# A change to a kernel

A Trainium2 kernel in raw Bass. Each change is traced through the code before it is run; then its result is given, and at the end why.

## The inputs

From the reference program:

~~~python
D_MODEL = 2048
BATCH = 1
SEQ = 512
DEPTH = 1
D_MIX = D_MODEL
NSA_HEADS = 8
NSA_KV_HEADS = 2
NSA_GROUP = NSA_HEADS // NSA_KV_HEADS
NSA_HEAD_DIM = 128
NSA_WIDTH = NSA_HEADS * NSA_HEAD_DIM
NSA_KV_WIDTH = NSA_KV_HEADS * NSA_HEAD_DIM
CMP_BLOCK = 32
CMP_STRIDE = 16
SLC_BLOCK = 64
SLC_TOP_N = 16
WINDOW = 512
SLC_QBLK = 64
WIN_QBLK = 128
RWKV_WIDTH = D_MIX - NSA_WIDTH
RWKV_HEAD_DIM = 64
RWKV_HEADS = RWKV_WIDTH // RWKV_HEAD_DIM
DECAY_LORA = 64
AAA_LORA = 64
SHIFT_COLS = 3 * RWKV_WIDTH + DECAY_LORA + AAA_LORA
NUM_BUCKETS = 32
MAX_DISTANCE = 1024
NORM_EPS = 1e-6
RWKV_GN_EPS = 64e-5
COL_Q = NSA_WIDTH
COL_KV = 6 * NSA_KV_WIDTH
COL_GATE = 3 * NSA_HEADS
COL_ZA = NSA_WIDTH
COL_ZB = RWKV_WIDTH
IN_COLS = COL_Q + COL_KV + COL_GATE + COL_ZA + SHIFT_COLS + COL_ZB
DEPTH_2 = 2
CHUNK = 64
Q_BLOCK = 128
N_MIXERS = 2
EPS = 1e-6
A_HEADS = 16
A_NOPE = 128
A_ROPE = 64
A_QK = A_NOPE + A_ROPE
A_V = 128
A_Q_LORA = 512
A_KV_LORA = 512
A_WIDTH = A_HEADS * A_V
def setup_inputs(seed=0):
    out = dict(first_inputs(seed))
    for name, value in second_inputs(seed + 1).items():
        if name != "x":
            out[name + "_2"] = value
    return out
def setup_inputs(seed=0):
    import zlib
    import numpy as np
    out = dict(_drawn_inputs(seed))
    spreads = {}
    factors = {'cmp_pos_k': 8.0,
     'rwkv_ln_b': 3.672,
     'a_norm_2': 8.0,
     'a_q_norm_2': 8.0,
     'a_kv_norm_2': 8.0,
     'a_q_gain_2': 8.0,
     'a_k_gain_2': 8.0,
     'b_norm_2': 4.89,
     'b_q_gain_2': 8.0,
     'b_k_gain_2': 8.0,
     'b_lambda_q2_2': 36.07,
     'b_lambda_k2_2': 9.693,
     'b_subln_2': 178.058,
     'b_lambda_q1_2': 2.824,
     'b_lambda_k1_2': 5.071}
    for name, (base, spread) in spreads.items():
        noise = np.random.default_rng([zlib.crc32(name.encode()), seed]).standard_normal(out[name].shape)
        drawn = base * np.exp(spread * noise) if base else spread * noise
        out[name] = __import__('jax').numpy.asarray(drawn.astype(out[name].dtype))
    for name, factor in factors.items():
        out[name] = (out[name] * factor).astype(out[name].dtype)
    return out
~~~

## The kernel

This version passes the check below. Parts that the changes do not touch are left out, as marked.

~~~python
from contextlib import ExitStack, contextmanager
import numpy as np
import concourse.bass as bass
from concourse import mybir
F32 = mybir.dt.float32
F32R = mybir.dt.float32r
I32 = mybir.dt.int32
ALU = mybir.AluOpType
ACT = mybir.ActivationFunctionType
AX = mybir.AxisListType.X
P = 128
T = 512
# ... lines 13 to 32 left out
NGATE = 24
AH, AV = 16, 128
# ... lines 35 to 37 left out
BH = 8
# ... lines 39 to 47 left out
    at, out = 0, {}
# ... lines 49 to 52 left out
def constants():
# ... lines 54 to 57 left out
        at, w = cols[name]
# ... lines 59 to 63 left out
    swap = np.zeros((P, P))
# ... lines 65 to 100 left out
    for base, rows in ((0, ROWS0), (P, ROWS1)):
        at = base
# ... lines 103 to 118 left out
def aligned(nc):
    return (nc.sbuf_base + 31) // 32 * 32
class Kernel:
    def __init__(self, nc, ctx, dram):
        self.nc, self.ctx, self.d = nc, ctx, dram
        cc, nconst = const_cols()
        at = [aligned(nc)]
# ... lines 126 to 134 left out
        at.append(aligned(nc))
# ... lines 136 to 148 stand in the diff
        self.MIXD = [nc.dram_tensor(f"mixed_scratch_{x}", [KT, P, T], F32).ap() for x in ("hi", "lo")]
# ... lines 150 to 166 left out
    def sb(self, name, shape, dt=F32):
        return self.ctx.enter_context(self.nc.sbuf_tensor(name, shape, dt))
    def sem(self, name):
        if self.scoped is None:
            return self.ctx.enter_context(self.nc.semaphore(name))
        self.scoped.append(self.nc.alloc_semaphore(name=name))
# ... lines 173 to 181 left out
        at, n = self.cc[name]
        return self.C[:, at + a:at + (n if b is None else b)]
    def prm(self, name, i=0):
        return self.PRM[:, bass.ds(i + PC[name], 1)]
    def arena(self, *sizes):
        at, out = 0, []
# ... lines 188 to 194 left out
def f32(ap):
    return ap.bitcast(F32)
# ... lines 197 to 203 left out
        at = 0
# ... lines 205 to 220 left out
def start(k, st, res_out):
    nc, d, B, C = k.nc, k.d, k.PSB, k.c
    _, xa, tm, dg, ra, cols = k.arena(8 * T, TB * D, 4 * T, TB * P, 2 * P, 16)
    X = xa.rearrange("p (b n) -> p b n", n=D)
    TM = [tm[:, j * T:(j + 1) * T] for j in range(4)]
    DG = dg.rearrange("p (b t) -> p b t", t=P)
    rows = ra.rearrange("p (b n) -> p b n", n=P)
# ... lines 228 to 250 left out
    with nc.Block() as block:
# ... lines 252 to 292 left out
                nc.tensor.matmul(RSB[:, b * P:(b + 1) * P], C("ones"), DG[:, b, :], start=True, stop=True).then_inc(spread, 1)
# ... lines 294 to 306 left out
        def _(act):
            A = nc.scalar.activation
            def copy(n):
                b, g = by_act[n]
                to, frm = block_of(b, g)
                act.wait_ge(turned, 4 * b + g + 1)
                A(to, frm, ACT.Copy).then_inc(a_copied, 1)
# ... lines 314 to 342 left out
            def scale(c):
                if c >= 4:
                    if c % 2:
                        dve.wait_ge(low_v, c // 2 - 1)
                    else:
                        dve.wait_ge(low_p, c // 2 - 1)
                V.scalar_tensor_tensor(out=TM[c % 4], in0=k.RES[:, c, :], scalar=k.prm("pre_g", c), in1=RSB[:, :], op0=ALU.mult, op1=ALU.mult).then_inc(scaled, 1)
# ... lines 350 to 384 left out
    def add(self, w, c0, k0, nk, width=P):
# ... lines 386 to 389 left out
        self.units.append((parts, nk, sum(width for _, width in parts), self.filled[n % 4]))
# ... lines 391 to 397 left out
        _, nk, width, _ = self.units[n]
# ... lines 399 to 404 left out
        at = 0
# ... lines 406 to 408 left out
    def split_high(self, act, n):
        if n >= len(self.units):
            return
        act.wait_ge(self.s_in[n % 4], self.units[n][3])
        if n >= 4:
            self.used(act, n - 4)
        self.nc.scalar.activation(self.shaped(self.high, n), self.shaped(self.raw, n), ACT.Copy).then_inc(self.s_high, 1)
# ... lines 416 to 420 left out
    def matmuls(self, pe, n, bank, xh, xl, k0, start, stop, part=None):
        _, nk, width, _ = self.units[n]
        if part != 1:
            pe.wait_ge(self.s_low, n + 1)
        mm = self.nc.tensor.matmul
# ... lines 426 to 436 left out
        mm = self.nc.tensor.matmul
# ... lines 438 to 451 left out
        mm = self.nc.tensor.matmul
# ... lines 453 to 459 left out
    def tokens(self, pe, n, bank, blocks, xh, xl, k0, start=True, stop=True):
        _, nk, width, _ = self.units[n]
        pe.wait_ge(self.s_low, n + 1)
        mm = self.nc.tensor.matmul
# ... lines 464 to 491 left out
        for _, _, c0 in order[0:2]:
# ... lines 493 to 499 left out
        self.at = [0, 0, at]
        self.flat = [k.STG[:, :, :].rearrange("p a t -> p (a t)"), k.RES[:, :, :].rearrange("p a t -> p (a t)"), k.AR]
        self.size = [2 * T, KT * T, ARENA]
    def take(self, n):
        for j in range(3):
            if self.at[j] + n <= self.size[j]:
                self.at[j] += n
                return self.flat[j][:, self.at[j] - n:self.at[j]]
        assert False, (n, self.at)
    def tiles(self, n, t=T):
        return self.take(n * t).rearrange("p (a t) -> p a t", t=t)
# ... lines 511 to 514 left out
def nsa(k, st, tiles, ntile, res_out):
    nc, d = k.nc, k.d
    B, C = k.PSB, k.c
# ... lines 518 to 522 left out
    VTF = room.take(4 * TB * HD)
    VT = VTF.rearrange("p (r g b d) -> p r g b d", r=2, g=NKV, b=TB)
    FB = VTF[:, 0:T + P]
# ... lines 526 to 528 left out
    Z, EV, S = room.tiles(2), room.tiles(2), room.tiles(3)
    PTC, TM = room.take(T), room.take(T)
# ... lines 531 to 780 left out
            def copy(n):
                br, tb = br_tb(n)
                act.wait_ge(s_tr, n + 1)
                if n % 4 == 0 and n >= NI:
                    act.wait_ge(s_pv, n // 4 - 2)
                if br == 2:
                    w = wid(n)
                    A(PTC[0:w, tb * P:(tb + 1) * P], B[2 + n % 2][0:w, 0:P], ACT.Copy).then_inc(s_pt, 1)
                else:
                    A(PT[br][:, 0:tb + 1, tb * P:(tb + 1) * P], B[2 + n % 2][:, 0:(tb + 1) * P].rearrange("p (b t) -> p b t", t=P), ACT.Copy).then_inc(s_pt, 1)
# ... lines 791 to 910 left out
            def scale(n):
                h, (br, tb), w, j = n // NI, br_tb(n), wid(n), n % 3
                dve.wait_ge(s_exp, n + 1)
                TS(MX[:, 12 + j:13 + j], MX[:, 8 + j:9 + j], 1e-30, None, ALU.max).then_inc(s_sum, 1)
                dve.wait_ge(s_sum, n + 1)
                V.reciprocal(MX[:, 16 + j:17 + j], MX[:, 12 + j:13 + j]).then_inc(s_rec, 1)
                dve.wait_ge(s_rec, n + 1)
                gc = (1, 2, 0)[br] * NH + h
                TTn(MX[:, 20 + j:21 + j], MX[:, 16 + j:17 + j], G[:, tb, gc:gc + 1], ALU.mult).then_inc(s_gate, 1)
                dve.wait_ge(s_gate, n + 1)
                TS(S[:, j, 0:w], S[:, j, 0:w], MX[:, 20 + j:21 + j], None, ALU.mult).then_inc(s_p, 1)
            def output(h):
                dve.wait_ge(s_pv, 3 * h + 3)
                dve.wait_ge(evac_d, where[ZA0 + h] + 1)
                if h:
                    dve.wait_ge(s_xl, h)
                TTn(TM, B[4 + h % 2][:, :], Z[:, h % 2, :], ALU.mult).then_inc(s_out, 1)
# ... lines 928 to 967 left out
    def wait(self, eng, i, *steps):
        for s in steps if i >= 0 else ():
            e, name = s.split(".")
            eng.wait_ge(self.sem[e], i * self.n[e] + self.order[e][name])
    def did(self, instruction, e, name):
        assert self.order[e][name] == self.next[e] % self.n[e] + 1, (e, name, self.next[e] % self.n[e])
        self.next[e] += 1
        instruction.then_inc(self.sem[e], 1)
def rwkv(k, st, tiles, first, OU):
    nc, d = k.nc, k.d
    room = Room(k, 8 * T)
    take = room.take
# ... lines 980 to 985 left out
    AR = k.STG
# ... lines 987 to 997 left out
    SQ = take(T)
# ... lines 999 to 1008 left out
    NL = len(LEVELS)
    C, B = k.c, k.PSB
    DECAY = -float(np.exp(-0.5))
    HC = NCH // 2
    heads, halves, levels = range(2), range(2), range(1, NL)
    A_, B_, K_, V_ = 1, 2, 3, 4
    N = Marks(k, "rwkvp",
              pe=["zw", "za", "ss", "rk", "tV", "tB", "tK", "tA", "bs"],
              act=["sgw", "sqk", "sga", "root", "rb", "ew", "ewi", "ewp", "am", "tokV", "tokB", "tokK", "tokA"],
              dve=["z0", "dr", "mr", "dk", "mk", "dv", "mv", "nmax", "nrec", "scan", "lp", "kn", "ba", "bt", "kp", "kt", "at", "rt", "bo", "wc", "bon"])
    G = Marks(k, "rwkvg", pe=["g0", "g1", "g2", "g3", "lm"], dve=["gb0", "gb1", "gb2", "gb3", "t0a", "tt0a", "t0b"])
    S = Marks(k, "rwkvs",
              pool=[f"lot{l}" for l in levels],
              pe=[f"{x}{h}{l}" for l in levels[:-1] for x in "xt" for h in halves] + ["uv"] + [f"{x}{h}{NL - 1}" for x in "xt" for h in halves] + ["pt0", "pt1", "gt0", "h0", "gt1", "h1", "q", "y"] + [f"s{c}" for c in range(1, NCH - 1)] + ["yf"],
              act=[f"xc{h}{l}" for l in levels for h in halves] + ["uvc", "ptc0", "ptc1"],
              dve=[f"ta{h}{l}" for l in levels for h in halves] + ["gti", "hb", "qt"] + [f"su{c}" for c in range(1, NCH - 1)])
# ... lines 1025 to 1049 left out
    def blk(b):
        return slice(b * P, (b + 1) * P)
    def rows(e):
        return slice(64 * e, 64 * e + 64)
# ... lines 1054 to 1418 left out
            def root(i):
                N.wait(act, i, "dve.nmax")
                N.did(A(RQ[:, 1, :, :], RQ[:, 0, :, :], ACT.Sqrt), "act", "root")
# ... lines 1422 to 1441 left out
            def out_squares(i):
                E.wait(act, i, "pe.cen")
                E.wait(act, i - 1, "pe.vt")
                if 1 <= i <= NPAIR - KEPT:
                    act.wait_ge(o_spill, 32 * i)
                E.did(A(SQ, B[7][:, :], ACT.Square), "act", "sqy")
                E.did(A(Y, B[7][:, :], ACT.Copy), "act", "yc")
# ... lines 1449 to 1780 left out
class Angles:
# ... lines 1782 to 1784 left out
        self.PF, self.CF, self.ANG, self.KF = t[0:4]
# ... lines 1786 to 1789 left out
        self.DM, self.COS, self.SIN = k.angles()
# ... lines 1791 to 1801 left out
        V = self.k.nc.vector
# ... lines 1803 to 1812 left out
    def turns(self, dve, shift):
        V, ANG, KF, KI = self.k.nc.vector, self.ANG, self.KF, self.KI
# ... lines 1815 to 1826 left out
    def wrap(self, dve, out):
        V, ANG, KF = self.k.nc.vector, self.ANG, self.KF
# ... lines 1829 to 1843 left out
def mixed_out(k, st, OU, angles):
    nc = k.nc
    Y = k.AR[:, 8 * T:24 * T].rearrange("p (c t) -> p c t", t=T)
    SQ, ACC = k.STG, k.AR[:, 30 * T:31 * T]
# ... lines 1848 to 1935 left out
def latent_units(st, w, wq, wkv, w_out):
    KU, QRU, QNU, VU, OU, AU = {}, {}, {}, {}, {}, {}
# ... lines 1938 to 1943 left out
    NP = AH // 2
# ... lines 1945 to 1961 left out
        QRU[i] = q_unit(i, AV, 64)
        QNU[i] = q_unit(i, 0, AV)
# ... lines 1964 to 1968 left out
def latent(k, st, units, res_out):
    nc, d = k.nc, k.d
    B, C = k.PSB, k.c
    heads, steps, halves = range(2), range(TB), range(2)
    NP = AH // 2
# ... lines 1974 to 1976 left out
    def take(n, w=0):
        o[w] += n
        assert o[w] <= ends[w], (w, o)
# ... lines 1980 to 1987 stand in the diff
    PT = XB[:, 0:4, :].rearrange("p a t -> p (a t)").rearrange("p (e b q) -> p e b q", e=2, b=TB)
    VT = XB[:, 4:6, :].rearrange("p a t -> p (a t)").rearrange("p (b n) -> p b n", b=TB)
    HI = XB[:, 6:8, :]
    KPR, RSA = (k.AR[:, n * T:(n + 1) * T] for n in (30, 31))
    RM, RS, RQ = take(24, 1), take(16, 1), [take(8, 1), take(8, 1)]
# ... lines 1993 to 1999 stand in the diff
    XO = {1: (k.XHT[8:], k.XLT[8:]), 0: (CH_, CL)}
    RT = [COS, SIN] + [DM[:, b, :] for b in range(TB)]
    SQO, ACC = k.STG, KPR
    NHI = [k.XHT[c] for c in range(8)] + [k.XLT[c] for c in range(8)]
    NLO = [k.ARR[:, c, :] for c in range(KT)]
    SB, TBK, OB, FB, MB = B[0:2], B[2:4], B[4], B[5:7], B[7]
    OBK = (MB, FB[0], FB[1])
    AU, KU, QRU, QNU, VU, OU = units
# ... lines 2008 to 2016 stand in the diff
    for i in range(NP):
        st.by[KU[i]] = lambda eng, i=i: N.wait(eng, i, "pe.k1")
        st.by[QRU[i]] = lambda eng, i=i: N.wait(eng, i, "pe.qr")
        st.by[QNU[i]] = lambda eng, i=i: N.wait(eng, i, "pe.qn1")
        st.by[VU[i]] = lambda eng, i=i: V_.wait(eng, i, "pe.b")
    O = Marks(k, "mlao", pe=["v0", "v1"], dve=["o0", "o1", "lo"], act=["hi"])
    kp_q, kp_s, kp_m, kp_c, gk = (k.sem("kpe_" + x) for x in ("square", "step", "mul", "sums", "gains"))
    a_evac, a_sig, a_sq, a_sum, a_mean, a_root, a_rec, a_norm, a_hi, a_lo = (k.sem("lat_" + x) for x in (
# ... lines 2025 to 2035 left out
    def rows(e):
        return slice(64 * e, 64 * e + 64)
    def blk(b):
        return slice(b * P, (b + 1) * P)
# ... lines 2040 to 2046 left out
    with nc.Block() as block:
# ... lines 2048 to 2121 left out
        def _(pe):
            mm = nc.tensor.matmul
# ... lines 2124 to 2130 stand in the diff
                N.did(st.features(pe, KU[i], FB[e][:, :], e * P, CH_, CL, 4), "pe", f"k{e}")
# ... lines 2132 to 2135 left out
            def key_sums(i, e):
                N.wait(pe, i, f"act.sk{e}")
                if e == 0:
                    N.wait(pe, i - 1, "dve.meanq")
# ... lines 2140 to 2149 left out
            def rotary(i):
                N.wait(pe, i, "dve.kr0")
# ... lines 2152 to 2164 stand in the diff
            def query_sums(i, e):
                N.wait(pe, i, f"act.sq{e}")
                last = sums(SQ[:, e, :], (2 + e) * TB)
                if e:
                    N.did(last, "pe", "qns")
            def value(i, j):
# ... lines 2171 to 2190 stand in the diff
                    R.wait(pe, i, f"dve.p{u}{e}")
# ... lines 2192 to 2241 left out
            def mean_square(c):
                pe.wait_ge(a_sq, c + 1)
                mm(SB[c // 4][:, :], C("ones"), SQ[:, c % 3, :], start=(c % 4 == 0), stop=(c % 4 == 3)).then_inc(a_sum, 1)
# ... lines 2245 to 2249 left out
            def rotary_key_swap():
                pe.wait_ge(kp_s, 1)
                mm(FB[0][:, :], C("swap"), KPR, start=True, stop=True).then_inc(kp_m, 1)
            after = {t: [lambda t=t: mean_square(t - 2)] for t in range(2, 10)}
            after.update({10: [rotary_key], 11: [rotary_key_swap], 13: [lambda: key(0, 0), lambda: key(0, 1)], 14: [lambda: key_sums(0, 0), lambda: key_sums(0, 1)],
                          15: [lambda: key_factors(0, 0), lambda: key_factors(0, 1), lambda: rotary(0), lambda: query(0, 0)],
                          16: [lambda: swap(0), lambda: query(0, 1), lambda: rotary_sums(0)], 17: [lambda: query_sums(0, 0), lambda: query_sums(0, 1)],
                          AT - 1: [lambda: scores(0, 0)]})
            first_tiles()
            for t in range(2, AT):
                tile(t)
                for f in after.get(t, ()):
                    f()
            for i in range(NP):
# ... lines 2264 to 2283 left out
                if more:
                    for e in heads:
                        key_factors(q, e)
# ... lines 2287 to 2306 stand in the diff
            out_unit(0, 0, 0)
            values(NP - 1, 1)
            for n in (1, 2):
                out_unit(n, 0, 0)
# ... lines 2311 to 2315 left out
            S.wait(pe, NP - 1, "dve.b31")
# ... lines 2317 to 2319 left out
        def _(act):
            A = nc.scalar.activation
# ... lines 2322 to 2335 stand in the diff
                N.did(A(RS[:, at:at + 2 * TB], RM[:, at:at + 2 * TB], ACT.Sqrt), "act", "root" + x)
# ... lines 2337 to 2346 left out
            def copy(i, u):
                if u == 0:
                    O.wait(act, i - 1, "pe.v1")
                if u == 2:
                    O.wait(act, i, "pe.v0")
                for e in heads:
                    R.wait(act, i, f"pe.t{u}{e}")
                    R.did(A(PT[:, e, :, blk(u % 2)], TBK[e][:, :].rearrange("p (b t) -> p b t", t=P), ACT.Copy), "act", f"c{u}{e}")
# ... lines 2355 to 2383 left out
            def rotary_key_square():
                act.wait_ge(a_evac, KPE_TILE + 1)
                act.wait_ge(a_sum, 8)
                A(SQ[:, 2, :], KPR, ACT.Square).then_inc(kp_q, 1)
            def square_and_high(n):
                act.wait_ge(h_add, n + 1)
                A(k.XHT[n], k.RES[:, n, :], ACT.Copy, scale=k.prm("a_norm", n)).then_inc(h_hi, 1)
                if n >= 2:
                    act.wait_ge(h_stat, n - 1)
# ... lines 2393 to 2400 stand in the diff
                    for h in halves:
# ... lines 2402 to 2418 left out
            for i in range(NP):
# ... lines 2420 to 2436 left out
                copy(i, 1)
                value_copy(i, 1)
# ... lines 2439 to 2454 stand in the diff
            last = UT + 4 * NP + 3
            for n in range(KT):
# ... lines 2457 to 2462 left out
                A(SQO[:, n % 2, :], RT[n % 6], ACT.Square).then_inc(o_sq, 1)
# ... lines 2464 to 2469 stand in the diff
                    nc.gpsimd.tensor_copy(ACC, SQO[:, 0, :]).then_inc(o_acc, 1)
# ... lines 2471 to 2474 left out
        def _(dve):
            V = nc.vector
            TTn, STT, TS = V.tensor_tensor, V.scalar_tensor_tensor, V.tensor_scalar
            def do(name, ins):
# ... lines 2479 to 2490 stand in the diff
                do("meank", STT(out=RM[:, 0:2 * TB].rearrange("p (e b) -> p e b", e=2), in0=MB[:, 0:2 * TB].rearrange("p (e b) -> p e b", e=2), scalar=1.0 / QK, in1=kpc, op0=ALU.mult, op1=ALU.add))
            def key_diagonals(i):
                N.wait(dve, i, "act.rootk")
                do("reck", V.reciprocal(RS[:, 0:2 * TB], RS[:, 0:2 * TB]))
                N.wait(dve, i, "dve.reck")
                for e in heads:
# ... lines 2497 to 2518 stand in the diff
                N.wait(dve, i, "dve.meanr")
                do("meanq", STT(out=RM[:, 2 * TB:4 * TB].rearrange("p (e b) -> p e b", e=2), in0=MB[:, 2 * TB:4 * TB].rearrange("p (e b) -> p e b", e=2), scalar=1.0 / QK, in1=RM[:, 4 * TB:6 * TB].rearrange("p (b e) -> p e b", e=2), op0=ALU.mult, op1=ALU.add))
                N.wait(dve, i, "act.rootq")
                do("recq", V.reciprocal(RS[:, 2 * TB:4 * TB], RS[:, 2 * TB:4 * TB]))
                N.wait(dve, i, "dve.recq")
                do("rq", TS(RQ[i % 2], RS[:, 2 * TB:4 * TB], QK ** -0.5, None, ALU.mult))
            def bias(i, u):
                S.wait(dve, i, f"pe.s{u}")
                N.wait(dve, i, "dve.rq")
# ... lines 2528 to 2538 left out
            def scale(i, u):
                for e in heads:
                    j = 2 * (u % 2) + e
                    x = S_[:, u % 2, e, :]
                    S.wait(dve, i, f"act.x{u}{e}")
                    R.did(V.reciprocal(MX[:, 8 + j:9 + j], MX[:, 4 + j:5 + j]), "dve", f"r{u}{e}")
                    R.wait(dve, i, f"dve.r{u}{e}")
                    R.did(TS(x, x, MX[:, 8 + j:9 + j], None, ALU.mult), "dve", f"p{u}{e}")
            def output(i, j):
                O.wait(dve, i, f"pe.v{j}")
                if j == 0:
                    dve.wait_ge(z_in[i % 2], 16 * (i // 2) + 16)
                z = Z[i % 2][:, :, half(j)]
                O.did(TTn(z, OB[:, :].rearrange("p (e q) -> p e q", e=2), z, ALU.mult), "dve", f"o{j}")
# ... lines 2553 to 2653 left out
            for i in range(NP):
# ... lines 2655 to 2679 left out
                    low(i - 1)
# ... lines 2681 to 2695 stand in the diff
            for n in range(KT):
# ... lines 2697 to 2719 left out
def layer3(k, st, units, carry):
    nc, d = k.nc, k.d
    B, C = k.PSB, k.c
    HALF = range(2)
    NS = 2 * TB
    XH, XL, ACC = carry
# ... lines 2726 to 2731 left out
    def take(n, w=0):
        o[w] += n
        assert o[w] <= ends[w], (w, o)
        return flat[w][:, o[w] - n:o[w]]
    def tiles(n, w=0):
        return take(n * T, w).rearrange("p (a t) -> p a t", t=T)
    QF, KF = tiles(2, 3), tiles(2, 3)
    QNH, QNL, KNH, KNL = ([k.RESR[:, 4 + 2 * n + c, :] for c in HALF] for n in range(4))
    OUTS = tiles(8, 3)
    S_ = take(4 * T, 3).rearrange("p (j c t) -> p j c t", c=2, t=T)
    TM = k.EXT[:, 0:2, :]
# ... lines 2743 to 2746 left out
        return x.rearrange("p (b n) -> p b n", b=2)
# ... lines 2748 to 2753 stand in the diff
    PQF, CQF = take(TB, 2), take(TB, 2)
    PQI, CQI = take(TB, 2).bitcast(I32), take(TB, 2).bitcast(I32)
    RC = take(TB, 2)
    SG = k.STG
    PI, CI = PT[:, 0, :].bitcast(I32), PT[:, 1, :].bitcast(I32)
    PF, CF, ANG = PT[:, 2, :], PT[:, 3, :], TM[:, 0, :]
# ... lines 2760 to 2762 left out
    FB, SB, TBK, OB, MB = B[0:2], B[2:4], B[4], B[5:7], B[7]
# ... lines 2764 to 2768 left out
    p_scores, p_turned, p_values, p_osq, p_qsum, p_ksum, p_rk, p_v, p_lam, p_ot = (s("d_pe_" + x) for x in (
        "scores", "turned", "values", "out_sums", "q_sums", "k_sums", "key_factors", "v_tokens", "lambda", "out_turned"))
    v_bias, v_max, v_nmax, v_rec, v_pa, v_prob, v_evac, v_rqr, v_rqx, v_dg, v_key, v_osr, v_o, v_oz, v_lo, v_lam, v_gate, v_rs = (s("d_dve_" + x) for x in (
        "biased", "max", "scaled_max", "recips", "first", "probs", "evacuated", "q_recip", "q_factor", "diag", "keys", "out_recip", "out", "out_gated", "out_low", "lambda", "gated", "norm"))
    a_kroot, a_exp, a_pt, a_sq, a_root, a_rs, a_sig, a_os, a_oroot, a_hi, a_lam, a_oc = (s("d_act_" + x) for x in (
        "key_roots", "exps", "pt", "squares", "roots", "norm", "sigmoid", "out_squares", "out_root", "out_high", "lambda", "out_copied"))
# ... lines 2775 to 2780 stand in the diff
    def blk(b):
        return slice(b * P, (b + 1) * P)
# ... lines 2783 to 2795 left out
    with nc.Block() as block:
# ... lines 2797 to 2840 left out
        def _(pe):
# ... lines 2842 to 2880 left out
            def out_sums(b):
                if b + 1 < BH:
                    pe.wait_ge(a_root, b + 2)
# ... lines 2884 to 2891 stand in the diff
                    last = mm(MB[:, :], C("ones"), TM[:, j, :], start=(j == 0), stop=(j == 1))
                last.then_inc(p_osq, 1)
            def sums(p, n, x0, done):
                pe.wait_ge(a_sq, 4 * p + 2 * n + 2)
# ... lines 2896 to 2899 left out
                for c in HALF:
                    for b in range(TB):
                        at = n * NS + c * TB + b
                        last = mm(MB[:, at:at + 1], SQ[:, c, blk(b)], C("ones", 0, 1), start=True, stop=True)
                last.then_inc(done, 1)
# ... lines 2905 to 2913 stand in the diff
                        pe.wait_ge(v_evac, evacs(p, 2 + c))
                    last = st.tokens(pe, U0 + 16 * p + 8 + u, FB[c], (2 * c, 2 * c + 1), XH, XL, 4 * u, u == 0, u == 3)
# ... lines 2916 to 2919 left out
            def row_norm():
                mm(OB[0][:, :], C("ones"), ACC, start=True, stop=True).then_inc(p_rs, 1)
# ... lines 2922 to 3012 left out
                    out_turned(n - 1)
# ... lines 3014 to 3022 stand in the diff
            def exps(a, u):
                g = nth(a, u)
                for c in HALF:
# ... lines 3026 to 3028 left out
                    Ac(x, x, ACT.Exp, scale=slope(a), bias=MX[:, 6 + j:7 + j], accum_out=MX[:, 12 + j:13 + j]).then_inc(a_exp, 1)
            def copy(a, u):
                act.wait_ge(p_turned, nth(a, u) + 1)
                if u == 0 and a:
                    act.wait_ge(p_values, 2 * a)
                if a == 0 and u == 0:
                    act.wait_ge(pos_s, NPOS)
                Ac(PTH[:, :, blk(u)], TBK[:, :].rearrange("p (b t) -> p b t", t=P), ACT.Copy).then_inc(a_pt, 1)
            def square(p, i):
# ... lines 3038 to 3042 left out
# ... lines 3043 to 3048 stand in the diff
                for c in HALF:
                    act.wait_ge(v_evac, evacs(p, c))
                    Ac(QNH[c], QF[:, c, :], ACT.Copy).then_inc(a_qhi, 1)
            def key_high(p):
                if p:
                    act.wait_ge(p_scores, NS * p)
                for c in HALF:
                    act.wait_ge(v_key, 2 * p + c + 1)
                    Ac(KNH[c], KF[:, c, :], ACT.Copy).then_inc(a_khi, 1)
            def root(p):
                act.wait_ge(p_qsum, p + 1)
                if p:
                    act.wait_ge(v_rqx, p)
                Ac(RQM[:, 0:NS], MB[:, 0:NS], ACT.Sqrt, scale=1.0 / HD, bias=LM[:, 6:7]).then_inc(a_root, 1)
                for c in HALF:
                    act.wait_ge(p_rk, 2 * p + c + 1)
                    Ac(SQ[:, c, :], OB[c][:, :], ACT.Sqrt, scale=1.0 / HD, bias=LM[:, 6:7]).then_inc(a_kroot, 1)
# ... lines 3066 to 3070 left out
            def out_squares(b, halves=HALF):
                for j in halves:
                    act.wait_ge(p_values, 2 * b + j + 1)
                    if b:
                        act.wait_ge(v_lo, 2 * b)
                    Ac(TM[:, j, :], ob(b)[j][:, :], ACT.Square).then_inc(a_os, 1)
# ... lines 3077 to 3098 left out
            for p in range(BH):
# ... lines 3100 to 3128 left out
                if a >= 0:
# ... lines 3130 to 3135 stand in the diff
                    high(b)
# ... lines 3137 to 3184 left out
        def _(dve):
            V = nc.vector
            TTn, STT, TS = V.tensor_tensor, V.scalar_tensor_tensor, V.tensor_scalar
# ... lines 3188 to 3197 left out
            def distances():
                npos = [0]
                def do(ins):
                    npos[0] += 1
                    ins.then_inc(pos_s, 1)
                    dve.wait_ge(pos_s, npos[0])
# ... lines 3204 to 3303 left out
            def output(b):
                dve.wait_ge(a_oroot, b + 1)
                V.reciprocal(RS, RS).then_inc(v_osr, 1)
                dve.wait_ge(v_osr, b + 1)
                dve.wait_ge(v_gate, 2 * b + 2)
                for j in HALF:
                    STT(out=TM[:, j, :], in0=ob(b)[j][:, :], scalar=k.prm("subln", j), in1=RS, op0=ALU.mult, op1=ALU.mult).then_inc(v_o, 1)
                for j in HALF:
                    dve.wait_ge(v_o, 2 * b + j + 1)
                    STT(out=TM[:, j, :], in0=TM[:, j, :], scalar=1.0 - LAM_INIT, in1=Z[b % 2][:, j, :], op0=ALU.mult, op1=ALU.mult).then_inc(v_oz, 1)
            def low(b):
                for j in HALF:
                    dve.wait_ge(a_hi, 2 * b + j + 1)
                    if b >= BH - 2:
                        TTn(XL[2 * b + j], TM[:, j, :], f32(XH[2 * b + j]), ALU.subtract).then_inc(v_lo, 1)
                    else:
                        TTn(r32(HL[:, 2 + j, :]), TM[:, j, :], HL[:, j, :], ALU.subtract).then_inc(v_lo, 1)
            def out_evac(n):
                st.used(dve, OU[n, 1])
                dve.wait_ge(rt_in[n % 4], 16 * (n // 4) + 16)
                if n >= 2:
# ... lines 3325 to 3330 stand in the diff
                if p:
# ... lines 3332 to 3430 left out
def layers(k, dram, stop):
    st = Stream(k, "w")
    tiles, first = layer1_tiles(st, dram["w_in"][0, :, :])
    mixed_units = first_out_units(st, dram["w_out"][0, :, :])
    units = latent_units(st, dram["a_w_in_2"][0, :, :], dram["a_w_q_up_2"][0, :, :], dram["a_w_kv_up_2"][0, :, :], dram["a_w_out_2"][0, :, :])
    last = diff_units(st, dram["b_w_in_2"][0, :, :], dram["b_w_out_2"][0, :, :])
# ... lines 3437 to 3456 left out
def kernel(**inputs):
# ... lines 3458 to 3463 left out
    dram = {n: nc.dram_tensor(n, a.shape, mybir.dt.from_np(a.dtype), kind="ExternalInput").ap() for n, a in arrays.items()}
    dram["out"] = nc.dram_tensor("out", (1, T, D), F32, kind="ExternalOutput").ap()
# ... lines 3466 to 3468 left out
~~~

## The check

Each version is built for the chip and then run in the instruction-level simulator with its race detector on. The run must end, and the outputs must be finite and agree with the reference within bounds. A version can fail by a data race, a semaphore race, a deadlock, NaN or inf, wrong values, a read of memory that it has not written, or a refusal by the build. The simulator fills memory that was never written with NaN and refuses most reads of bytes that still belong to an earlier tile.

## Change 1, to the kernel above

~~~diff
--- before.py
+++ after.py
@@ -136,13 +136,17 @@
         self.C = self.sb("C", [P, nconst])
         self.CR = nc.alloc_sbuf_tensor_at("CR", [P, 3, T], F32R, offset=at[3] + 4 * cc["bones"][0])
         self.PRM = self.sb("PRM", [P, 2 * P])
+        at.append(aligned(nc))
         self.STG = self.sb("STG", [P, 2, T])
+        self.STGR = nc.alloc_sbuf_tensor_at("STGR", [P, 2, T], F32R, offset=at[4])
         at = aligned(nc)
         self.AR = self.sb("AR", [P, ARENA])
         self.ARR = nc.alloc_sbuf_tensor_at("ARR", [P, KT, T], F32R, offset=at + 4 * 8 * T)
+        self.SQR = nc.alloc_sbuf_tensor_at("SQR", [P, 2, T], F32R, offset=at + 4 * 24 * T)
         at = aligned(nc)
         self.EXT = self.sb("EXT", [P, EXTRA, T])
         self.EXTR = nc.alloc_sbuf_tensor_at("EXTR", [P, EXTRA, T], F32R, offset=at)
+        self.ONESR = self.sb("ONESR", [P, P], F32R)
         self.PSB = [ctx.enter_context(nc.psum_tensor(f"PS{i}", [P, T], F32)) for i in range(8)]
         self.PROJ = nc.dram_tensor("proj_scratch", [NPROJ, P, T], F32).ap()
         self.RESD = nc.dram_tensor("residual_scratch", [KT, P, T], F32).ap()
@@ -1980,8 +1984,14 @@
         return k.AR[:, o[w] - n:o[w]]
     def tiles(n, w=0):
         return take(n * T, w).rearrange("p (a t) -> p a t", t=T)
-    KN, QN = ([tiles(2) for _ in halves] for _ in range(2))
-    QRG, KR, SQ, SWS = tiles(2), tiles(2), tiles(3), take(T)
+    KNH, KNL, QNH = ([k.EXTR[:, 2 * n + j, :] for j in halves] for n in range(3))
+    QRH = k.EXTR[:, 6, :]
+    QNL = [k.ARR[:, j, :] for j in halves]
+    QRL, KRH, KRL = (k.ARR[:, n, :] for n in (2, 3, 4))
+    take(5 * T)
+    KF, KRF, QRF, SGT = tiles(2), take(T), take(T), tiles(2)
+    take(T)
+    SQ, SWS = tiles(3), take(T)
     XA, XB = (x[:, 0:8, :] for x in (k.XHF, k.XLF))
     S_ = XA[:, 0:4, :].rearrange("p (j e) t -> p j e t", j=2)
     Z = [XA[:, 4:6, :], XA[:, 6:8, :]]
@@ -1993,7 +2003,7 @@
     MX, GK, KPC = take(12, 1), take(1, 1), take(TB, 1)
     DM, COS, SIN = k.angles()
     RAW = k.AR[:, 8 * T:16 * T].rearrange("p (a t) -> p a t", t=T)
-    GT, SG, RN = k.STG, (QRG[:, 1, :], KR[:, 1, :]), SWS
+    GT, SG, RN = k.STG, (SGT[:, 0, :], SGT[:, 1, :]), SWS
     Y = k.AR[:, 8 * T:24 * T].rearrange("p (c t) -> p c t", t=T)
     FIRST = [B[2], B[3], B[5], B[6]]
     CH_, CL = ([k.RESR[:, 8 * x + c, :] for c in range(8)] for x in halves)
@@ -2008,9 +2018,11 @@
     AT = 25
     UT = KU[1]
     N = Marks(k, "mlap",
-              pe=["k0", "k1", "kn", "rk0", "rk1", "qr", "qn0", "sw", "qn1", "qrs", "qns"],
-              act=["sk0", "sk1", "rootk", "sqr", "sq0", "sq1", "rootq"],
-              dve=["ck0", "ck1", "meank", "reck", "dg0", "dg1", "kg0", "kr0", "kg1", "kr1", "qg", "cq0", "sws", "qc", "qa", "cq1", "meanr", "meanq", "recq", "rq"])
+              pe=["k0", "k1", "kn", "rk0", "rk1", "qr", "qn0", "qn1", "qrs", "qns"],
+              act=["sk0", "sk1", "rootk", "kh0", "kh1", "krh", "sqr", "sq0", "sq1", "rootq"],
+              pool=["kl0", "kl1", "krl"],
+              dve=["ck0", "ck1", "meank", "reck", "dg0", "dg1", "kg0", "kr0", "kg1", "kr1", "qg", "cqh0", "cq0", "cqh1", "cq1", "meanr", "meanq", "recq", "rq"])
+    W = Marks(k, "mlar", pe=["sw"], dve=["sws", "qc", "qa"], act=["qrh"], pool=["qrl"])
     V_ = Marks(k, "mlav", pe=["a", "b"], act=["a", "b"])
     S = Marks(k, "mlas", pe=[f"s{u}" for u in steps], dve=[f"{x}{u}{e}" for u in steps for e in heads for x in "bm"], act=[f"x{u}{e}" for u in steps for e in heads])
     R = Marks(k, "mlat", dve=[f"{x}{u}{e}" for u in steps for e in heads for x in "rp"], pe=[f"t{u}{e}" for u in steps for e in heads], act=[f"c{u}{e}" for u in steps for e in heads])
@@ -2124,7 +2136,10 @@
             ident = C("ident")
             def key(i, e):
                 if i:
-                    N.wait(pe, i - 1, ("dve.sws", "dve.cq1")[e])
+                    if e:
+                        N.wait(pe, i - 1, "dve.cq1", "act.sq1")
+                    else:
+                        W.wait(pe, i - 1, "dve.sws")
                 else:
                     pe.wait_ge(kp_s, 4)
                     pe.wait_ge(a_lo, 8)
@@ -2152,13 +2167,13 @@
                 N.did(st.features(pe, QRU[i], FB[0][:, :], 0, CH_, CL, 0), "pe", "qr")
             def query(i, e):
                 if e:
-                    N.wait(pe, i, "dve.cq0")
+                    N.wait(pe, i, "dve.cq0", "act.sq0")
                 else:
                     N.wait(pe, i, "dve.kr1")
                 N.did(st.features(pe, QNU[i], FB[1][:, :], e * P, CH_, CL, 0), "pe", f"qn{e}")
             def swap(i):
                 N.wait(pe, i, "dve.qg", "act.sqr")
-                N.did(mm(FB[0][:, :], C("swap"), QRG[:, i % 2, :], start=True, stop=True), "pe", "sw")
+                W.did(mm(FB[0][:, :], C("swap"), QRF, start=True, stop=True), "pe", "sw")
             def rotary_sums(i):
                 N.wait(pe, i, "act.sqr")
                 N.did(sums(SQ[:, 2, :], 4 * TB, 2), "pe", "qrs")
@@ -2171,20 +2186,27 @@
                 if i + 1 < NP:
                     N.wait(pe, i + 1, f"dve.ck{j}")
                 else:
-                    N.wait(pe, i, ("dve.sws", "dve.cq1")[j])
+                    if j:
+                        N.wait(pe, i, "dve.cq1", "act.sq1")
+                    else:
+                        W.wait(pe, i, "dve.sws")
                 V_.did(st.tokens(pe, VU[i], FB[j], (2 * j, 2 * j + 1), CH_, CL, 4), "pe", "ab"[j])
             def scores(i, u):
                 if u == 0:
                     if i == 0:
                         pe.wait_ge(a_mean, 2)
-                    N.wait(pe, i, "dve.cq1", "dve.qa", "dve.kr1")
+                    N.wait(pe, i, "dve.cq1", "pool.krl")
+                    W.wait(pe, i, "pool.qrl")
                     S.wait(pe, i - 1, "dve.b31")
                 else:
                     S.wait(pe, i, f"dve.b{u - 1}1")
                 for e in heads:
-                    mm(SB[e][:, :], QN[i % 2][:, e, blk(u)], KN[i % 2][:, e, :], start=True, stop=False)
-                for e in heads:
-                    last = mm(SB[e][:, :], QRG[rows(e), i % 2, blk(u)], KR[rows(e), i % 2, :], start=False, stop=True)
+                    mm(SB[e][:, :], QNH[e][:, blk(u)], KNH[e], start=True, stop=False)
+                    mm(SB[e][:, :], QNH[e][:, blk(u)], KNL[e], start=False, stop=False)
+                    mm(SB[e][:, :], QNL[e][:, blk(u)], KNH[e], start=False, stop=False)
+                for q, x in ((QRH, KRH), (QRH, KRL), (QRL, KRH)):
+                    for e in heads:
+                        last = mm(SB[e][:, :], q[rows(e), blk(u)], x[rows(e), :], start=False, stop=(q is QRL))
                 S.did(last, "pe", f"s{u}")
             def turned(i, u):
                 for e in heads:
@@ -2287,20 +2309,19 @@
                 scores(i, 3)
                 if more:
                     rotary(q)
+                    query(q, 0)
+                    swap(q)
                 else:
                     out_unit(1, 1)
                 values(i, 0)
-                if more:
-                    query(q, 0)
                 turned(i, 2)
                 if more:
-                    swap(q)
                     query(q, 1)
-                    rotary_sums(q)
                 else:
                     out_unit(2, 1)
                 turned(i, 3)
                 if more:
+                    rotary_sums(q)
                     query_sums(q, 0)
                     scores(q, 0)
                     query_sums(q, 1)
@@ -2322,14 +2343,26 @@
             def key_square(i, e):
                 N.wait(act, i, f"dve.ck{e}")
                 N.wait(act, i - 1, "pe.qns")
-                N.did(A(SQ[:, e, :], KN[i % 2][:, e, :], ACT.Square), "act", f"sk{e}")
+                N.did(A(SQ[:, e, :], KF[:, e, :], ACT.Square), "act", f"sk{e}")
             def rotary_square(i):
                 N.wait(act, i, "dve.qg")
                 N.wait(act, i - 1, "pe.qrs")
                 N.did(A(SQ[:, 2, :], FB[0][:, :], ACT.Square), "act", "sqr")
             def query_square(i, e):
                 N.wait(act, i, f"dve.cq{e}", f"pe.rk{e}")
-                N.did(A(SQ[:, e, :], QN[i % 2][:, e, :], ACT.Square), "act", f"sq{e}")
+                N.did(A(SQ[:, e, :], FB[1][:, :], ACT.Square), "act", f"sq{e}")
+            def key_high(i, e):
+                N.wait(act, i, f"dve.kg{e}")
+                S.wait(act, i - 1, "pe.s3")
+                N.did(A(KNH[e], KF[:, e, :], ACT.Copy), "act", f"kh{e}")
+            def rotary_key_high(i):
+                N.wait(act, i, "dve.kr1")
+                S.wait(act, i - 1, "pe.s3")
+                N.did(A(KRH, KRF, ACT.Copy), "act", "krh")
+            def rotary_high(i):
+                W.wait(act, i, "dve.qa")
+                S.wait(act, i - 1, "pe.s3")
+                W.did(A(QRH, QRF, ACT.Copy), "act", "qrh")
             def root(i, x):
                 at = 0 if x == "k" else 2 * TB
                 N.wait(act, i, "dve.mean" + x)
@@ -2393,8 +2426,8 @@
                 A(GT[:, n % 2, :], k.RES[:, n, :], ACT.Square).then_inc(h_sq, 1)
             after = {6: [lambda: mean_root(0)], 7: [lambda: split_ahead(0)], 10: [rotary_key_square, lambda: mean_root(1)], 11: [lambda: split_ahead(1)],
                      13: [lambda: key_square(0, 0), lambda: key_square(0, 1), lambda: st.split_high(act, KU[0] + 3)], 14: [lambda: root(0, "k")],
-                     15: [lambda: st.split_high(act, QRU[0] + 3), lambda: rotary_square(0), lambda: query_square(0, 0), lambda: st.split_high(act, QNU[0] + 3)],
-                     16: [lambda: query_square(0, 1)], 17: [lambda: root(0, "q")]}
+                     15: [lambda: st.split_high(act, QRU[0] + 3), lambda: key_high(0, 0), lambda: key_high(0, 1), lambda: rotary_key_high(0), lambda: rotary_square(0), lambda: query_square(0, 0), lambda: st.split_high(act, QNU[0] + 3)],
+                     16: [lambda: rotary_high(0), lambda: query_square(0, 1)], 17: [lambda: root(0, "q")]}
             for n in range(KT):
                 square_and_high(n)
                 if n == 13:
@@ -2439,16 +2472,21 @@
                 st.split_high(act, UT + 4 * i + 5)
                 if not more:
                     high(i - 1)
+                if more:
+                    key_high(q, 0)
+                    key_high(q, 1)
+                    rotary_key_high(q)
+                    rotary_square(q)
                 exps(i, 3)
-                if more:
-                    rotary_square(q)
-                copy(i, 2)
                 if more:
                     query_square(q, 0)
                 st.split_high(act, UT + 4 * i + 6)
                 if more:
+                    rotary_high(q)
+                copy(i, 2)
+                copy(i, 3)
+                if more:
                     query_square(q, 1)
-                copy(i, 3)
                 if more:
                     root(q, "q")
             high(NP - 1)
@@ -2464,6 +2502,16 @@
                 A(NHI[n], RT[n % 6], ACT.Copy, scale=k.prm("b_norm", n)).then_inc(o_hi, 1)
         @block.gpsimd
         def _(pool):
+            Pt = nc.gpsimd.tensor_tensor
+            for i in range(NP):
+                for e in heads:
+                    N.wait(pool, i, f"act.kh{e}")
+                    S.wait(pool, i - 1, "pe.s3")
+                    N.did(Pt(KNL[e], KF[:, e, :], f32(KNH[e]), ALU.subtract), "pool", f"kl{e}")
+                N.wait(pool, i, "act.krh")
+                N.did(Pt(KRL, KRF, f32(KRH), ALU.subtract), "pool", "krl")
+                W.wait(pool, i, "act.qrh")
+                W.did(Pt(QRL, QRF, f32(QRH), ALU.subtract), "pool", "qrl")
             for n in range(KT):
                 pool.wait_ge(o_sq, n + 1)
                 if n == 0:
@@ -2479,12 +2527,14 @@
                 N.did(ins, "dve", name)
             def key_copy(i, e):
                 N.wait(dve, i, f"pe.k{e}")
-                S.wait(dve, i - 2, "pe.s3")
-                do(f"ck{e}", V.tensor_copy(KN[i % 2][:, e, :], FB[e][:, :]))
+                N.wait(dve, i - 1, f"pool.kl{e}")
+                do(f"ck{e}", V.tensor_copy(KF[:, e, :], FB[e][:, :]))
             def query_copy(i, e):
                 N.wait(dve, i, f"pe.qn{e}")
-                S.wait(dve, i - 2, "pe.s3")
-                do(f"cq{e}", V.tensor_copy(QN[i % 2][:, e, :], FB[1][:, :]))
+                S.wait(dve, i - 1, "pe.s3")
+                do(f"cqh{e}", V.tensor_copy(QNH[e], FB[1][:, :]))
+                N.wait(dve, i, f"dve.cqh{e}")
+                do(f"cq{e}", TTn(QNL[e], FB[1][:, :], f32(QNH[e]), ALU.subtract))
             def key_means(i):
                 N.wait(dve, i, "pe.kn")
                 kpc = KPC.unsqueeze(1).broadcast_to([P, 2, TB])
@@ -2497,22 +2547,23 @@
                     r = RS[:, e * TB:(e + 1) * TB].unsqueeze(2).broadcast_to([P, TB, P])
                     do(f"dg{e}", TTn(SQ[:, e, :].rearrange("p (b t) -> p b t", t=P), C("ident").unsqueeze(1).broadcast_to([P, TB, P]), r, ALU.mult))
             def keys(i):
+                N.wait(dve, i - 1, "pool.krl")
                 for e in heads:
                     N.wait(dve, i, f"pe.rk{e}")
-                    x = KN[i % 2][:, e, :]
+                    x = KF[:, e, :]
                     do(f"kg{e}", STT(out=x, in0=x, scalar=GK, in1=FB[e][:, :], op0=ALU.mult, op1=ALU.mult))
-                    do(f"kr{e}", TTn(KR[rows(e), i % 2, :], KPR[rows(e), :], FB[e][rows(e), :], ALU.mult))
+                    do(f"kr{e}", TTn(KRF[rows(e), :], KPR[rows(e), :], FB[e][rows(e), :], ALU.mult))
             def rotary_gain(i):
                 N.wait(dve, i, "pe.qr")
-                S.wait(dve, i - 2, "pe.s3")
-                do("qg", TS(QRG[:, i % 2, :], FB[0][:, :], k.prm("q_gain", 1), None, ALU.mult))
+                W.wait(dve, i - 1, "pool.qrl")
+                do("qg", TS(QRF, FB[0][:, :], k.prm("q_gain", 1), None, ALU.mult))
             def rotary_turn(i):
-                x = QRG[:, i % 2, :]
-                N.wait(dve, i, "pe.sw")
-                do("sws", TTn(SWS, FB[0][:, :], SIN, ALU.mult))
-                do("qc", TTn(x, x, COS, ALU.mult))
-                N.wait(dve, i, "dve.qc")
-                do("qa", TTn(x, x, SWS, ALU.add))
+                x = QRF
+                W.wait(dve, i, "pe.sw")
+                W.did(TTn(SWS, FB[0][:, :], SIN, ALU.mult), "dve", "sws")
+                W.did(TTn(x, x, COS, ALU.mult), "dve", "qc")
+                W.wait(dve, i, "dve.qc")
+                W.did(TTn(x, x, SWS, ALU.add), "dve", "qa")
             def query_factors(i):
                 N.wait(dve, i, "pe.qns")
                 do("meanr", TS(RM[:, 4 * TB:6 * TB], MB[:, 4 * TB:6 * TB], 1.0 / QK, EPS, ALU.mult, ALU.add))
@@ -2681,15 +2732,17 @@
                 bias(i, 3)
                 if more:
                     rotary_gain(q)
-                output(i, 0)
                 if more:
                     query_copy(q, 0)
                     rotary_turn(q)
+                    scale(i, 3)
+                output(i, 0)
                 st.split_low(dve, UT + 4 * i + 6)
-                scale(i, 3)
                 if more:
                     query_copy(q, 1)
                     query_factors(q)
+                else:
+                    scale(i, 3)
             output(NP - 1, 1)
             low(NP - 1)
             last = UT + 4 * NP + 3
@@ -2748,6 +2801,7 @@
     VTH = [[values_of(k.XL[:, 12 + 2 * j + c, :]) for c in HALF] for j in HALF]
     VTL = [[values_of(x) for x in pair] for pair in ((k.CR[:, 0, :], k.CR[:, 1, :]), (k.CR[:, 2, :], k.EXTR[:, 6, :]))]
     SQ, HL = tiles(2, 2), tiles(4, 2)
+    SQH, SQL, TMH, TML = k.STGR, k.SQR, k.EXTR[:, 1, :], k.EXTR[:, 0, :]
     RB, RS = ACC, k.AR[:, 31 * T:32 * T]
     o[2], ends[2] = 32 * T, ARENA
     RQM, RQ, MX, LM = take(16, 2), [take(8, 2), take(8, 2)], take(36, 2), take(8, 2)
@@ -2775,6 +2829,8 @@
     o_spill, x_back, rt_in = s("d_out_spilled"), [s(f"d_x_back{j}") for j in range(3)], [s(f"d_res_in{j}") for j in range(4)]
     o_done = [s(f"d_out_stored{j}") for j in HALF]
     p_rs, g_os = s("d_pe_norm"), s("d_pool_out_squares")
+    v_ones = s("d_dve_ones")
+    a_sqhi, g_sqlo, g_ohi, g_olo = s("d_act_squares_high"), s("d_pool_squares_low"), s("d_pool_out_squares_high"), s("d_pool_out_squares_low")
     a_qhi, a_khi, v_qlo, v_klo, v_ptl, v_vhi = (s("d_" + x) for x in ("q_high", "k_high", "q_low", "k_low", "probs_low", "values_high"))
     for p in range(BH):
         st.by[U0 + 16 * p + 11] = lambda eng, p=p: eng.wait_ge(p_v, 2 * p + 2)
@@ -2884,8 +2940,9 @@
                 else:
                     pe.wait_ge(a_oroot, b)
                 if b < BH - 2:
-                    pe.wait_ge(g_os, b + 1)
-                    mm(MB[:, :], C("ones"), TM[:, 0, :], start=True, stop=True).then_inc(p_osq, 1)
+                    pe.wait_ge(g_olo, b + 1)
+                    mm(MB[:, :], k.ONESR[:, :], TMH, start=True, stop=False)
+                    mm(MB[:, :], k.ONESR[:, :], TML, start=False, stop=True).then_inc(p_osq, 1)
                     return
                 pe.wait_ge(a_os, 2 * b + 2)
                 for j in HALF:
@@ -2905,9 +2962,12 @@
             def key_factors(p):
                 if p >= 2:
                     pe.wait_ge(v_o, 2 * (p - 1))
+                if p == 0:
+                    pe.wait_ge(v_ones, 1)
                 for c in HALF:
-                    pe.wait_ge(a_sq, 4 * p + 2 + c + 1)
-                    mm(OB[c][:, :], C("ones"), SQ[:, c, :], start=True, stop=True).then_inc(p_rk, 1)
+                    pe.wait_ge(g_sqlo, 2 * p + c + 1)
+                    mm(OB[c][:, :], k.ONESR[:, :], SQH[:, c, :], start=True, stop=False)
+                    mm(OB[c][:, :], k.ONESR[:, :], SQL[:, c, :], start=False, stop=True).then_inc(p_rk, 1)
             def value_unit(p, u):
                 for c in HALF:
                     if u == 0:
@@ -3014,9 +3074,20 @@
             out_turned(KT - 1)
         @block.gpsimd
         def _(pool):
-            for b in range(BH - 2):
+            Pt = nc.gpsimd.tensor_tensor
+            def out_squares(b):
                 pool.wait_ge(a_os, 2 * b + 2)
-                nc.gpsimd.tensor_tensor(TM[:, 0, :], TM[:, 0, :], TM[:, 1, :], ALU.add).then_inc(g_os, 1)
+                Pt(TM[:, 0, :], TM[:, 0, :], TM[:, 1, :], ALU.add).then_inc(g_os, 1)
+                pool.wait_ge(g_os, b + 1)
+                nc.gpsimd.tensor_copy(TMH, TM[:, 0, :]).then_inc(g_ohi, 1)
+                pool.wait_ge(g_ohi, b + 1)
+                Pt(TML, TM[:, 0, :], f32(TMH), ALU.subtract).then_inc(g_olo, 1)
+            for p in range(BH):
+                if p >= 2:
+                    out_squares(p - 2)
+                for c in HALF:
+                    pool.wait_ge(a_sqhi, 2 * p + c + 1)
+                    Pt(SQL[:, c, :], SQ[:, c, :], f32(SQH[:, c, :]), ALU.subtract).then_inc(g_sqlo, 1)
         @block.scalar
         def _(act):
             Ac = nc.scalar.activation
@@ -3043,6 +3114,11 @@
                 else:
                     act.wait_ge(p_qsum, p + 1)
                 Ac(SQ[:, c, :], (QF, KF)[i // 2][:, c, :], ACT.Square).then_inc(a_sq, 1)
+            def square_high(p, c):
+                act.wait_ge(a_sq, 4 * p + 2 + c + 1)
+                if p:
+                    act.wait_ge(v_gate, 2 * p)
+                Ac(SQH[:, c, :], SQ[:, c, :], ACT.Copy).then_inc(a_sqhi, 1)
             def query_high(p):
                 if p:
                     act.wait_ge(p_scores, NS * p)
@@ -3130,6 +3206,8 @@
                     exps(a, 2)
                 for i in (2, 3):
                     square(p, i)
+                for c in HALF:
+                    square_high(p, c)
                 st.split_high(act, m + 9)
                 st.split_high(act, m + 10)
                 if b >= 0:
@@ -3325,6 +3403,7 @@
                     dve.wait_ge(p_ot, n - 1)
                 TTn(OT[n % 2], OUB[n % NFIRST][:, :], RT[n % 4], ALU.add).then_inc(v_evac, 1)
             row_norm()
+            V.tensor_copy(k.ONESR[:, :], C("ones")).then_inc(v_ones, 1)
             for p in range(BH):
                 a, b, m = p - 1, p - 2, U0 + 16 * p + 3
                 st.split_low(dve, m)
~~~

### Trace

1. Hunks in order.
 - Constructor: `STGR` over `STG`, `SQR` over `AR` 24T..26T, new `ONESR`.
 - `latent` buffers: K/Q high parts go to `EXTR` 0..6, low parts and `KRH` to `ARR` 0..4, with `KF, KRF, QRF, SGT` after them.
 - Marks: `sw, sws, qc, qa` move to `W`; pool marks are added.
 - PE: new waits, and `scores` becomes three F32R products per part.
 - PE, ACT and DVE loop reordering; a new Pool loop; `cqh`/`cq` pairs.
 - `layer3`: `SQH, SQL, TMH, TML`, new semaphores, split ones-products, Pool splits, `square_high`, and the `ONESR` write.

2. Arena addresses. `RAW` and `Y` start at 8T, and the old set takes 4+4+2+2+3+1 = 16T. The new set takes 5+2+1+1+2+1+3+1 = 16T. `ARR` 0..4 is 8T..12T, `KF` 13..14, `KRF` 15, `QRF` 16, `SGT` 17..18, gap 19, `SQ` 20..22, `SWS` 23. The reserved 5T is exactly `QNL, QRL, KRH, KRL`. Does `RAW` (8T..15T) collide with the first `KF` write? `key(0, e)` waits for `a_lo` 8, and `ck` follows it, so the RAW work counted there is over.

3. Is `EXT` free during `latent`? The placement of `k.angles()` is left out. `mixed_out` uses 8T..24T and 30T, which leaves six arena tiles, exactly enough for DM, COS and SIN. No printed latent line uses EXT. `ONESR` adds 512 bytes per partition; the total cannot be formed.

4. Mark order, since `did` asserts it.
 - PE first trip: `rk0, rk1, qr, qn0`, W `sw`, `qn1, qrs, qns`. The loop gives `qr, qn0, sw, qn1, qrs, qns`. Both match.
 - ACT: `sk0, sk1, rootk, kh0, kh1, krh, sqr, sq0, sq1, rootq` at t=13..17 and in the loop, with `qrh` counted in W.
 - DVE: `qg, cqh0, cq0, cqh1, cq1`, with W `sws, qc, qa` between. Pool: `kl0, kl1, krl`. All agree.

5. Single buffers now replace pairs. Can pair i+1 overwrite pair i?
 - `KNH, KRH, QRH, QNH` and the Pool lows each wait for `S` `pe.s3` of i-1. `cq` follows the `cqh` that has that wait.
 - `KF` waits for `pool.kl{e}` of i-1, which follows ACT's `kh`. `KRF` waits for `pool.krl`, and `QRF` for `pool.qrl`.
 - `kg` changes `KF` in place only after `pe.rk`, which comes after the square has gone through sums, root and diagonals. These overwrites close.

6. Do `scores` operands exist? `scores(i, 0)` waits for `cq1`, `pool.krl` and `pool.qrl`. `krl` is the third Pool count, so `kl0` and `kl1` are included, and each Pool step followed its ACT high part. Both QNH halves precede `cq1`. Each bank gets one `start=True`, then K=128 products, then K=64 products; `stop` goes to the QRL product by object identity, and both heads get it. The highs and lows are written under F32R names by ACT, DVE or Pool. The Pool operands are all SBUF; the PSUM subtraction is on DVE.

7. PSUM `FB[1]`: ACT now squares it directly. `query_square` waits for `cq{e}`, after both DVE reads. Its next writer, `query(i, 1)`, waits for `cq0` and `act.sq0`; `key(i+1, 1)` and the last `value` wait for `cq1` and `act.sq1`. For `FB[0]`, `sqr` waits for `qg`, `swap` waits for both, and the next user waits for W `sws`. The Trainium skill says two engines in one bank and quadrant collide even when both read; these waits keep them apart.

8. Deadlock in the latent loop, i=0, q=1.
 - PE: s3, rotary, qn0, swap, `values(0,0)`, `turned(0,2)`, qn1, `turned(0,3)`.
 - ACT: key highs, `sqr`, `exps(0,3)`, `sq0`, `split_high(UT+6)`, `rotary_high`, copies 2 and 3, `sq1`.
 - DVE: bias 3, `qg`, `cq0`, `qa`, scale 3, output 0, low UT+6, `cq1`.
 Unit UT+6 reuses UT+2, which is QRU[1] on the K, V, QR, QN order, so the split waits for `qr`. PE reaches `qr` right after s3, before `turned(0,2)`. `qr` itself needs `kr0`, ahead of the split. The split passes.

9. Continuing that trip: `swap` needs `sqr`, placed before `exps(0,3)`; DVE `scale(0,3)` needs that exp, which needs only bias 3. Output 0 needs values 0, issued before `turned(0,2)`. `scores(1, 0)` then needs `qrl`, from `qrh`, before the copies on ACT. On the last trip (`more` false) scale 3 follows output 0 and low, as before. Middle trips have the same shape.

10. End of latent: `NLO` reuses 8T..24T. Pool's last `qrl` precedes the last scores, and the loop's attention ends before the final evacuation code.

11. `layer3` in-place splits. If `SQ` starts at 24T (the take offset is left out), `SQL` is the same storage. Pool forms SQ minus SQH in place after `a_sqhi`; PE waits for `g_sqlo` 2p+c+1; ACT's key root writes SQ only after `p_rk`. Does `sums(..., 1, ...)` still read full key squares? Printed `root` uses only MB 0:NS with `p_qsum`; keys are normalised through OB, and no printed call needs the row sums. Its calls are left out.

12. `SQH` lies over `SG`. For p=1 `square_high` waits for `v_gate` 2, so pair 0's gates have consumed the sigmoid. The opposite danger, sigmoid before PE's SQH read, closes if sigmoid follows `root(p)`, which waits for `p_rk`; the z units follow the v units, but the call is left out. `CR` at `at[3]` makes a four-entry list, so `at[4]` is the new base if no later entry is hidden.

13. `TM`: Pool adds into EXT 0, waits `g_os`, copies to EXT 1, waits `g_ohi`, subtracts into EXT 0. The old EXT 1 value is spent by then. PE waits `g_olo` b+1, and DVE's `output` writes TM only after `a_oroot`. Pairs 6 and 7 keep the two-tile F32 sum, and Pool stops at b=5.

14. Does Pool's order block PE? Before splitting pair p it needs `a_os` 2(p-2)+2. `key_factors(p)` already needs `v_o` 2(p-1), so output p-2 must precede it, and `out_sums(p-2)` asks only for roots through p-1. That is consistent with out squares before `root(p)`. `ONESR` is written after `row_norm`, and first use waits `v_ones` 1; later uses are in PE order behind it.

15. The riskiest new access is `SQH` over the sigmoid storage; `v_gate` 2p closes one side, `p_rk` in `root` the other. Single-buffered latent operands are closed by `pe.s3`. No printed fault remains, so the forecast is a pass, with doubt only over left-out placement.

Verdict before the run: it passes the check (chance of passing: 80 in 100).

### Result

The version passed the check. It also gave the right result on a Trainium2 chip.

## Why change 1 passed

A near version failed with a data race:

~~~text
PsumBankConflict: PSUM bank conflict (core 0): Activation READ(PS6) and the earlier DVE READ(PS6) both use PSUM bank 6, partitions 0-31, and nothing orders them: the earlier instruction is DVE instruction #1601 and engine Activation is only synchronized with DVE instructions through #1600.
Prior Instruction I-22063 : DVE TensorCopy wait:S[mlap_pe]>=7 out=[dt.float32r@EXTR_56_set+2048:[[3584, 128], [1, 512]]] in=[dt.float32@PS6_set:[[512, 128], [1, 512]]]  update:S[mlap_dve]++1
[cut]
~~~

From that version to this one (the hunks that bear on the fault; 5 others are left out):

~~~diff
--- before.py
+++ after.py
@@ -2351,5 +2350,5 @@
                 N.did(A(SQ[:, 2, :], FB[0][:, :], ACT.Square), "act", "sqr")
             def query_square(i, e):
-                N.wait(act, i, f"pe.qn{e}", f"pe.rk{e}")
+                N.wait(act, i, f"dve.cq{e}", f"pe.rk{e}")
                 N.did(A(SQ[:, e, :], FB[1][:, :], ACT.Square), "act", f"sq{e}")
             def key_high(i, e):
@@ -2480,12 +2479,13 @@
                     rotary_square(q)
                 exps(i, 3)
+                if more:
+                    query_square(q, 0)
                 st.split_high(act, UT + 4 * i + 6)
                 if more:
                     rotary_high(q)
-                    query_square(q, 0)
                 copy(i, 2)
+                copy(i, 3)
                 if more:
                     query_square(q, 1)
-                copy(i, 3)
                 if more:
                     root(q, "q")
~~~

The rule is the Trainium skill's PSUM page: two engines on one bank and quadrant collide even when both only read. The message applies the same rule.

The change makes both DVE and ACT read the query projection from `FB[1]`. DVE's `query_copy` reads it twice, as `cqh{e}` and then `cq{e}`. ACT's `query_square` now squares `FB[1][:, :]`, where it formerly squared the SBUF copy. The line that holds is `N.wait(act, i, f"dve.cq{e}", f"pe.rk{e}")`: `cq{e}` completes after both DVE reads. In the other direction, `query(i, 1)` waits for `"dve.cq0", "act.sq0"`, and the next `FB[1]` writer for `"dve.cq1", "act.sq1"`.

The near version waited for `pe.qn{e}` instead. The message fits pair 0. `mlap_pe` at 7 is `qn0`, offset 2048 is 4 × 512, which is `QNH[0]`, and PS6 is `FB[1]`. So the DVE instruction is `cqh0`. The unordered ACT read is likely `sq0`; the message prints no ACT instruction.

The loop reorder is also in the diff. In the near version ACT issued `split_high(act, UT + 4 * i + 6)` before `query_square(q, 0)`. That unit's slot is released by `qr`, so the split does not wait for `sq0`.

The trace in hindsight. The forecast was right. Step 7 decided it: it found the two readers of `FB[1]` and the wait on `cq{e}`.

Step 1 is false in "K/Q high parts go to `EXTR` 0..6, low parts and `KRH` to `ARR` 0..4": `KNL`, a low part, is `EXTR` 2 and 3. Step 3 is false in "leaves six arena tiles": the printed uses take 17 tiles, and of 33 whole tiles 16 remain. Step 5 is false in "the Pool lows each wait for `S` `pe.s3`": only `kl{e}` waits so; `krl` and `qrl` follow it on the queue and wait for `krh` and `qrh`, which have that wait.

Steps 3, 8, 11 and 12 rested on left-out lines: the angles' place, unit order and slot release, the offset of `SQ`, and the sigmoid call. The pass settles those doubts for the simulator; the chip gave the right result as well.

To carry over. When a change makes a second engine read a PSUM bank directly, order its read against each of the first engine's reads of the same bank and quadrant, not only after the matmul that filled it. When the first reader's work is split into two instructions and the other engine is to read after both, the wait must cover the second.
